# A change to a kernel

A Trainium2 kernel in Tile. Each change is traced through the code before it is run; then its result is given, and at the end why.

## The inputs

From the reference program:

~~~python
D_MODEL = 1024
BATCH = 1
SEQ = 256
DEPTH = 2
CHUNK = 64
Q_BLOCK = 128
PLE_DIM = 256
MLA_HEADS = 4
MLA_NOPE = 64
MLA_ROPE = 32
MLA_V = 64
MLA_Q_RANK = 192
MLA_KV_RANK = 128
ROPE_THETA = 10000.0
DIFF_HEADS = 4
DIFF_QK = 64
DIFF_V = 2 * DIFF_QK
SB_HEADS = 4
SB_D = 64
REL_BUCKETS = 32
REL_MAX_DIST = 128
N_EXPERTS = 16
N_GROUPS = 4
EXPERTS_PER_GROUP = N_EXPERTS // N_GROUPS
TOP_K = 2
D_EXPERT = 512
MLA_IN = MLA_Q_RANK + MLA_KV_RANK + MLA_ROPE
DIFF_IN = 2 * DIFF_HEADS * 2 * DIFF_QK + DIFF_HEADS * DIFF_V
SB_IN = 3 * SB_HEADS * SB_D
D_IN = MLA_IN + DIFF_IN + SB_IN
D_MIX = MLA_HEADS * MLA_V + DIFF_HEADS * DIFF_V + SB_HEADS * SB_D
DEEPNORM_ALPHA = (2 * DEPTH) ** 0.25
DEEPNORM_BETA = (8 * DEPTH) ** -0.25
EPS = 1e-5
NEG_INF = -1e30
GLA_HEADS = 4
GLA_DK = 128
GLA_DV = 128
GLA_QK = GLA_HEADS * GLA_DK
GLA_V = GLA_HEADS * GLA_DV
GLA_GATE_RANK = 16
GLA_GATE_NORM = 16.0
GLA_CHUNK = 64
GMLP_GROUPS = 4
GMLP_GROUP_CH = 128
GMLP_CHUNK = 128
MOBA_HEADS = 4
def setup_inputs(seed=0):
    out = dict(first_inputs(seed))
    for name, value in second_inputs(seed + 1).items():
        if name != "x":
            out[name + "_2"] = value
    return out
def setup_inputs(seed=0):
    import zlib
    import numpy as np
    out = dict(_drawn_inputs(seed))
    spreads = {}
    factors = {'mla_q_norm': 8.0,
     'mla_kv_norm': 4.767,
     'w_gate_up_2': 2.763,
     'b_gate_2': 7.772,
     'gla_norm_w_2': 27.333,
     'gmlp_ln_g_2': 51.629,
     'gmlp_ln_b_2': 48.596,
     'gmlp_b_s_2': 2.992}
    for name, (base, spread) in spreads.items():
        noise = np.random.default_rng([zlib.crc32(name.encode()), seed]).standard_normal(out[name].shape)
        drawn = base * np.exp(spread * noise) if base else spread * noise
        out[name] = __import__('jax').numpy.asarray(drawn.astype(out[name].dtype))
    for name, factor in factors.items():
        out[name] = (out[name] * factor).astype(out[name].dtype)
    return out
~~~

## The kernel

This version passes the check below. Parts that the changes do not touch are left out, as marked.

~~~python
import math
from contextlib import ExitStack
import numpy as np
import concourse.bass as bass
import concourse.tile as tile
from concourse import mybir
F32 = mybir.dt.float32
F32R = mybir.dt.float32r
BF16 = mybir.dt.bfloat16
I32 = mybir.dt.int32
AF = mybir.ActivationFunctionType
OP = mybir.AluOpType
# ... lines 13 to 15 left out
D = 1024
KD = 8
NE = 16
# ... lines 19 to 23 left out
O2 = dict(gq=0, gk=512, gv=1024, gg=1536, glr=2048, gu=2064, gvv=2576, mq=3088, mk=3600, mv=4112, gl=4624)
# ... lines 25 to 28 left out
def t5_thresholds():
    import jax
    import jax.numpy as jnp
# ... lines 32 to 37 left out
def level_order():
    tau = t5_thresholds()
    order, theta = [15], [-1e9]
    for j in range(14, -1, -1):
        order.append(j)
        theta.append(float(-tau[j] + 1))
    for j in range(1, 16):
        order.append(16 + j)
        theta.append(float(tau[j - 1]))
# ... lines 47 to 50 left out
def make_consts():
    cols = []
    def put(name, a):
        a = np.asarray(a, np.float32).reshape(128, -1)
        CONST_COLS[name] = (sum(c.shape[1] for c in cols), a.shape[1])
        cols.append(a)
# ... lines 57 to 75 left out
    half = np.arange(16, dtype=np.float32)
# ... lines 77 to 82 left out
    return np.ascontiguousarray(np.concatenate(cols, 1))
def tiled(w, cols):
    k = w.shape[0] // 128
    parts = [np.ascontiguousarray(w[:, a:b].reshape(k, 128, b - a).transpose(1, 0, 2)).reshape(-1) for a, b in cols]
    return np.concatenate(parts)
N2 = [(0, 512), (512, 1024)]
def prep(inp):
    g = {k: np.asarray(v) for k, v in inp.items()}
# ... lines 91 to 101 left out
    a["w_gate"] = np.concatenate([tiled(g["w_gate"][l, e], [(0, 512)]) for l in range(L) for e in range(NE)])
    a["w_up"] = np.concatenate([tiled(g["w_up"][l, e], [(0, 512)]) for l in range(L) for e in range(NE)])
    a["w_down"] = np.concatenate([tiled(g["w_down"][l, e], N2) for l in range(L) for e in range(NE)])
    a["ple_proj"] = np.concatenate([tiled(g["ple_proj"][l], N2) for l in range(L)])
    a["ple_gate"] = np.concatenate([tiled(g["ple_gate"][l], N2) for l in range(L)])
    a["w_in2"] = np.concatenate([tiled(g["w_in_2"][l], [(o, o + n) for _, o, n in W2_ORDER]) for l in range(L)])
# ... lines 108 to 114 left out
    a["rb"] = g["router_b"].reshape(1, 16)
    a["wgu"] = np.concatenate([g["w_gate_up_2"], g["b_gate_2"][:, None, :]], 1)
    a["wsT"] = g["gmlp_w_s_2"].transpose(0, 3, 1, 2)
    order, _ = level_order()
    rel = g["rel_bias"]
    a["lev"] = np.stack([rel[np.asarray(order)], rel[np.asarray([order[0]] + order[:-1])]])
    cols = []
    for l in range(L):
        qn = np.pad(g["mla_q_norm"][l], (0, 64)).reshape(2, 128).T
        cols += [qn, g["mla_kv_norm"][l][:, None], g["diff_subln"][l][:, None], g["gla_norm_w_2"][l][:, None],
                 g["gmlp_b_s_2"][l].T]
    a["pcol"] = np.concatenate(cols, 1)
    a["lnp"] = np.stack([np.stack([np.concatenate([g[f"ln{i}_{c}" + s][l] for c in "gb"]) for l in range(L) for i in (1, 2)])
                         for s in ("", "_2")]).reshape(8, 2048)
    a["gln"] = np.stack([np.concatenate([g["gmlp_ln_g_2"][l], g["gmlp_ln_b_2"][l]]) for l in range(L)])
    a["lam"] = np.stack([np.concatenate([g["diff_lambda_" + n][l] for n in ("q1", "k1", "q2", "k2")]) for l in range(L)])
    a["const"] = make_consts()
    return {k: np.ascontiguousarray(v) for k, v in a.items()}
PC = dict(qn=0, kvn=2, subln=3, gnw=4, bs=5)
PCW = 9
def bcast_rows(ap, n=128):
    return bass.AP(tensor=ap.tensor, offset=ap.offset, ap=[[0, n]] + [list(q) for q in ap.ap[1:]])
import bisect
def np_rearrange(m, pattern, **sizes):
    left, right = (s.strip() for s in pattern.split("->"))
    def groups(s):
        out, cur = [], None
        for tok in s.replace("(", " ( ").replace(")", " ) ").split():
            if tok == "(":
                cur = []
            elif tok == ")":
                out.append(cur)
                cur = None
            elif cur is not None:
# ... lines 149 to 152 left out
    gl, gr = groups(left), groups(right)
    size, full = dict(sizes), []
    for g, n in zip(gl, m.shape):
        known = 1
        free = None
# ... lines 158 to 162 left out
        if free is not None:
            size[free] = n // known
        full += [(a, size[a]) for a in g]
    names = [a for a, _ in full]
    v = m.reshape([n for _, n in full]).transpose([names.index(a) for g in gr for a in g])
    return v.reshape([int(np.prod([size[a] for a in g])) for g in gr])
_MIRROR = {}
SB, PS, DR = 0, 1, 2
class VT:
    count = 0
    def __init__(self, rec, pool, space, shape, dtype, name, tag, bufs, cls=None):
        self.cls = cls
        self.rec, self.pool, self.space, self.shape, self.dtype = rec, pool, space, tuple(shape), dtype
        self.name, self.tag, self.bufs, self.real = name, tag, bufs, None
        self.key = (id(pool), tag or name)
        self.left = 0
        self.free = 0.0
        self.acc = []
        rec.bufs[self.key] = bufs
        if self.shape not in _MIRROR:
            _MIRROR[self.shape] = np.arange(int(np.prod(shape)), dtype=np.int32).reshape(shape)
        self.width = int(np.prod(shape[1:]))
    def get(self):
        if self.real is None:
            kw = dict(tag=self.tag, bufs=self.bufs) if self.tag else {}
            self.real = self.pool.tile(list(self.shape), self.dtype, name=self.name, **kw)
        return self.real
class V:
    __slots__ = ("t", "m", "chain", "dtype")
    def __init__(self, t, m, chain, dtype):
        self.t, self.m, self.chain, self.dtype = t, m, chain, dtype
# ... lines 194 to 196 left out
    def __getitem__(self, k):
        return V(self.t, self.m[k], self.chain + (("i", k),), self.dtype)
    def rearrange(self, pat, **kw):
        return V(self.t, np_rearrange(self.m, pat, **kw), self.chain + (("r", (pat, kw)),), self.dtype)
    def to_broadcast(self, shape):
        return V(self.t, np.broadcast_to(self.m, shape), self.chain + (("b", shape),), self.dtype)
    def bitcast(self, dt):
        return V(self.t, self.m, self.chain + (("c", dt),), dt)
    def real(self):
        a = self.t.get()
        for k, v in self.chain:
# ... lines 208 to 211 left out
            elif k == "b":
                a = a.to_broadcast(list(v))
# ... lines 214 to 216 left out
    def region(self):
# ... lines 218 to 220 left out
        w = t.width
        z = (0,) * (self.m.ndim - 1)
        p0, p1 = int(self.m[(0,) + z]) // w, int(self.m[(-1,) + z]) // w + 1
        g = max(1, (w + 63) // 64)
        b = np.zeros(w // g + 1, np.uint8)
# ... lines 226 to 232 stand in the diff
        self.rec, self.name = rec, name
    def __getattr__(self, fn):
        return lambda *a, **k: self.rec.add(self.name, fn, a, k)
class Pool:
    def __init__(self, rec, real, space, bufs):
        self.rec, self.real, self.space, self.bufs = rec, real, space, bufs
    def tile(self, shape, dtype, name, tag=None, bufs=None, cls=None):
        t = VT(self.rec, self.real, self.space, shape, dtype, name, tag, bufs or self.bufs, cls)
        return V(t, _MIRROR[t.shape], (), dtype)
QUOTA = {"dense": 4}
ENGINES = ("tensor", "vector", "scalar", "gpsimd", "sync")
TICK = 10240 / 3
# ... lines 245 to 251 stand in the diff
        if self.sink is not None:
# ... lines 253 to 259 stand in the diff
        ins = [a for a in list(args[1:]) + [v for k, v in kw.items() if k not in ("out", "accum_out")] if isinstance(a, V)]
        outs = [a for a in outs if isinstance(a, V)]
# ... lines 262 to 268 stand in the diff
        for views, w in ((ins, False), (outs, True)):
            for v in views:
                t = v.t
                if t not in o.tiles:
                    o.tiles.append(t)
                r = v.region()
                for q, r2, w2 in t.acc:
                    if (w or w2) and q is not o and r[0] < r2[1] and r2[0] < r[1] and r[2] & r2[2]:
                        deps.add(q.i)
                if w:
                    t.acc = [x for x in t.acc if not (r[0] <= x[1][0] and x[1][1] <= r[1] and not (x[1][2] & ~r[2]))]
                t.acc.append((o, r, w))
        o.deps = deps
# ... lines 282 to 301 stand in the diff
        for o in ops:
            o.wait = len(o.deps)
            for d in o.deps:
                users[d].append(o)
        slots = {k: [0.0] * n for k, n in self.bufs.items()}
        count = {k: np.zeros(len(ops) + 1, np.int32) for k in self.bufs}
        last = {}
        for o in ops:
            for t in o.new:
                t.first = o.i
            for t in o.tiles:
# ... lines 313 to 345 stand in the diff
                    if t.cls and live.get(t.cls, 0) >= QUOTA[t.cls]:
                        return None
                    if count[t.key][front:t.first].max() >= self.bufs[t.key]:
                        return None
                f = slots[t.key]
# ... lines 351 to 366 stand in the diff
                if best is None or c < best[1] - slack:
                    best = (o, c, s)
                if c <= now + 1:
                    break
            return best
        while len(seq) < len(ops):
            best = None
            for e, lst in ready.items():
                if not lst:
                    continue
                if e not in best_of:
                    best_of[e] = pick(e)
                c = best_of[e]
                if c is not None and (best is None or c[1] < best[1]):
                    best = c
            if best is None:
                stuck = [(o.i, o.eng, o.fn, o.src, [(t.name, t.tag, len(slots[t.key])) for t in o.new]) for l in ready.values() for o in l][:20]
                raise RuntimeError(f"no order found at {len(seq)} of {len(ops)}: {stuck}")
# ... lines 385 to 391 stand in the diff
                    if t.cls:
                        live[t.cls] = live.get(t.cls, 0) + 1
                    if t.first > front:
                        count[t.key][front:t.first] += 1
                    best_of.clear()
            dur = o.dur
            if o.eng == "tensor":
                tick = int(s / TICK)
                if cols.get(tick - 1, 0.0) < 3060:
                    dur = 2 * o.dur
                cols[tick] = cols.get(tick, 0.0) + o.cols
            elif o.table and table not in o.table:
# ... lines 404 to 412 stand in the diff
            if o.nbytes:
                dma = max(dma, end + 1200.0) + o.nbytes / 345.0
                end = dma + 900.0
            o.end, o.s = end, s
            seq.append(o)
            done[o.i] = True
            if o.i == front:
                front += int(np.argmin(done[front:]))
                best_of.clear()
            for t in o.tiles:
                t.left -= 1
                t.free = max(t.free, end)
                if not t.left:
                    bisect.insort(slots[t.key], t.free + 60.0)
                    if t.cls:
                        live[t.cls] -= 1
                    best_of.clear()
            for u in users[o.i]:
                if o.nbytes:
                    r = end + 100.0
                elif u.eng != o.eng:
                    r = end + o.lat
                elif o.eng in ("vector", "scalar", "gpsimd"):
                    r = end + 130.0
                else:
                    r = end
                rtime[u.i] = max(rtime[u.i], r)
# ... lines 440 to 452 stand in the diff
        x = self.call(o.eng, o.fn, o.args, o.kw)
        DUMP.append((x.ins.name if hasattr(x, 'ins') else str(x), o.s, o.dur, o.eng, o.fn, o.i, o.src))
    def call(self, eng, fn, args, kw):
        r = lambda a: a.real() if isinstance(a, V) else a
        return getattr(getattr(self.tc.nc, eng), fn)(*[r(a) for a in args], **{k: r(v) for k, v in kw.items()})
    def run(self):
        import time
        t0 = time.time()
        seq = self.order()
        print('order', time.time() - t0, len(seq), self.span)
        with self.tc.manual_schedule():
# ... lines 464 to 470 stand in the diff
                    self.issue(o)
SLACK = {"vector": 150.0, "scalar": 150.0}
def cost(o, ins, outs):
    o.nbytes, o.cols, o.table = 0, 0.0, ()
    size = lambda v: v.m.size // v.m.shape[0]
    n = size(outs[0]) if outs else 1
    psum = any(v.t.space == PS for v in ins + outs)
    if o.fn == "dma_start":
        o.nbytes = (outs[0] if outs else ins[0]).m.size * 4
        return {"sync": 450.0, "scalar": 60.0}.get(o.eng, 1000.0), 0.0
    if o.eng == "tensor":
        if o.fn == "transpose":
            k = ins[0].shape[0]
            o.cols = 4.0 * k if False else 2.0 * k
            return 109.0 if k > 64 else 80.0, 200.0
        lhsT = o.args[1]
        m, rows = lhsT.shape[1], lhsT.shape[0] / 128
        if lhsT.dtype == F32R:
            d = max(0.4222 * n, 107.0 if m > 64 else 54.0)
        elif lhsT.dtype == BF16:
# ... lines 491 to 493 left out
        o.cols = d * 2.4 * rows
        return d, 200.0
    if o.eng == "scalar":
        if o.fn == "activation":
            o.table = TABLES.get(o.args[2].name if len(o.args) > 2 else o.kw["func"].name, ())
        d = 0.84 * n + (75.0 if psum else 95.0)
        return d + (93.0 if "accum_out" in o.kw else 0.0), 210.0
    if o.eng == "vector":
        two = o.fn in ("tensor_tensor", "tensor_add", "tensor_sub", "tensor_mul", "scalar_tensor_tensor", "bn_stats", "tensor_reduce",
                       "reciprocal")
        if o.fn in ("tensor_reduce", "bn_stats", "bn_aggr"):
            n = size(ins[0])
        if o.fn == "reciprocal":
# ... lines 507 to 510 left out
def trace_src():
    import sys
    f, out = sys._getframe(3), []
    while f is not None and len(out) < 3 and f.f_code.co_name != "build":
# ... lines 515 to 517 left out
class XT:
    def __init__(self, hi, lo):
        self.hi, self.lo = hi, lo
class HV:
    def __init__(self, f, k):
        self.f, self.k = f, k
    def __getitem__(self, key):
        _, h, n = key
        return self.f[h // 2].rearrange("p (h n) -> p h n", n=256)[0:self.k, h % 2, n]
class Model:
    def __init__(self, tc, A, ctx):
        self.nc, self.A = Recorder(tc), A
        def pool(n, kind=SB, **k):
            return Pool(self.nc, ctx.enter_context(tc.tile_pool(name=n, bufs=1, **k)), kind, 1)
        self.cp = pool("const")
        self.ring = pool("ring")
# ... lines 534 to 539 left out
    def nm(self, s):
        self.n += 1
        return f"{s}_{self.n}"
    def ps(self, name="ps", cls=None):
        return self.pp.tile([128, 512], F32, name=self.nm(name), tag="ps", bufs=8, cls=cls)
    def t2k(self, name, dt=F32, bufs=21):
        return self.work.tile([128, 512], dt, name=self.nm(name), tag="t2k", bufs=bufs)
    def sm(self, cols, name="sm", dt=F32):
        assert cols <= 64
        if cols > 16:
            return self.small.tile([128, cols], dt, name=self.nm(name), tag="sm64", bufs=6)
        return self.small.tile([128, cols], dt, name=self.nm(name), tag="sm", bufs=40)
    def x4(self, name, shape=(128, 4, 256)):
        return self.acts.tile(list(shape), F32R, name=self.nm(name), tag="x4", bufs=12)
    def xT(self, name, nt=2):
        return XT([self.x4(name) for _ in range(nt)], [self.x4(name) for _ in range(nt)])
    def htile(self, name):
        return self.acts.tile([128, 2, 1024], F32, name=self.nm(name), tag="h", bufs=2)
    def wblock(self, ap, off, kt, nb):
        nc = self.nc
        out = []
        step = min(kt, 1024 // nb)
        for c in range(0, kt, step):
            kk = min(step, kt - c)
            raw = self.ring.tile([128, 1024], F32, name=self.nm("raw"), tag="raw", bufs=5)
            hi = self.ring.tile([128, 1024], F32R, name=self.nm("whi"), tag="whi", bufs=6)
            lo = self.ring.tile([128, 1024], F32R, name=self.nm("wlo"), tag="wlo", bufs=6)
            w = kk * nb
            nc.sync.dma_start(raw[:, :w], bass.AP(tensor=ap.tensor, offset=ap.offset + off + c * nb,
                                                  ap=[[kt * nb, 128], [1, w]]))
            nc.scalar.copy(hi[:, :w], raw[:, :w])
            nc.vector.tensor_sub(lo[:, :w], raw[:, :w], hi[:, :w])
            out.append((hi[:, :w].rearrange("p (k n) -> p k n", n=nb), lo[:, :w].rearrange("p (k n) -> p k n", n=nb), c, kk))
        return out
    def mm_ops(self, x, w):
        ops = []
        for hi, lo, c, kk in w:
            for j in range(kk):
                k = c + j
                ops += [(x.hi[k // 4][:, k % 4], hi[:, j]), (x.lo[k // 4][:, k % 4], hi[:, j])]
            for j in range(kk):
                k = c + j
                ops += [(x.hi[k // 4][:, k % 4], lo[:, j])]
        return ops
    def mm_tok(self, ps, x, w, t, nb, start=True, stop=True):
        ops = self.mm_ops(x, w)
        for i, (xx, ww) in enumerate(ops):
            self.nc.tensor.matmul(ps[:, :nb], xx[:, t * 128:(t + 1) * 128], ww[:, :nb],
                                  start=start and i == 0, stop=stop and i == len(ops) - 1)
    def mm_feat(self, out, x, w, c0, m):
        ops = self.mm_ops(x, w)
        for i, (xx, ww) in enumerate(ops):
            self.nc.tensor.matmul(out, ww[:, c0:c0 + m], xx, start=(i == 0), stop=(i == len(ops) - 1))
    def split_ps(self, hi, lo, ps, scale=None):
        nc = self.nc
        if scale is None:
            nc.scalar.copy(hi, ps)
            nc.vector.tensor_sub(lo, ps, hi)
# ... lines 598 to 624 stand in the diff
        return t
    def layernorm(self, acc, resid, lnp, hnew, x, t, alpha=ALPHA):
        nc = self.nc
        tt = [self.t2k("lnt") for _ in range(2)]
        st = self.sm(12, "st")
        for n in range(2):
            sl = slice(n * 512, n * 512 + 512)
            nc.vector.scalar_tensor_tensor(tt[n], resid[:, t, sl], alpha, acc[n], op0=OP.mult, op1=OP.add)
            nc.vector.bn_stats(st[:, n * 6:n * 6 + 6], tt[n])
        mv = self.sm(2, "mv")
        nc.vector.bn_aggr(mv, st.rearrange("p (a b) -> p a b", b=6))
        rs = self.rsqrt(mv[:, 1:2], 1e-5, 1)
        for n in range(2):
# ... lines 638 to 640 left out
            nc.vector.scalar_tensor_tensor(hnew[:, t, sl], tt[n], rs, lnp[:, 1024 + n * 512:1536 + n * 512],
                                           op0=OP.mult, op1=OP.add)
            if x is not None:
                self.feat(hnew[:, t, sl], x, n, t)
    def setup(self):
        nc, A = self.nc, self.A
# ... lines 647 to 649 left out
        self.c = {k: ct[:, o:o + n] for k, (o, n) in CONST_COLS.items()}
# ... lines 651 to 663 left out
        pos = self.cp.tile([128, 2, 2], I32, name="pos")
# ... lines 665 to 672 left out
        ki = self.sm(64, "ki", I32)
# ... lines 674 to 676 left out
        c1 = float(np.float32(6.28125))
        rest = 2 * math.pi - c1
        c2 = float((np.array([rest], np.float32).view(np.uint32) & np.uint32(0xFFFFF000)).view(np.float32)[0])
        c3 = float(np.float32(rest - c2))
        r = ang
        for cc in (c1, c2, c3):
            r2 = self.sm(64, "rr")
            nc.vector.scalar_tensor_tensor(r2, kf, -cc, r, op0=OP.mult, op1=OP.add)
            r = r2
        PI, TP, LIM = math.pi, 2 * math.pi, 3.1415925
        def wrap(v):
            for cmp, sgn, lim in ((OP.is_gt, -TP, PI), (OP.is_lt, TP, -PI)):
# ... lines 689 to 698 left out
        nc.vector.tensor_scalar(rc, r, PI / 2, None, op0=OP.add)
# ... lines 700 to 707 left out
    def load_x(self):
        nc, A = self.nc, self.A
        x = self.xT("x")
        for i in range(2):
            raw = self.ring.tile([128, 4, 256], F32, name=self.nm("raw"), tag="raw", bufs=5)
            nc.sync.dma_start(raw, A["xT"][:, 4 * i:4 * i + 4])
            nc.scalar.copy(x.hi[i], raw)
            nc.vector.tensor_sub(x.lo[i], raw, x.hi[i])
# ... lines 716 to 718 left out
    def rope(self, dst, src, kind, t, heads):
# ... lines 720 to 722 left out
        s4 = src.rearrange("p h (a b) -> p h a b", a=2)
        a = self.work.tile([128, heads, 2, 16], F32, name=self.nm("ropa"), tag="rop", bufs=6)
        b = self.work.tile([128, heads, 2, 16], F32, name=self.nm("ropb"), tag="rop", bufs=6)
# ... lines 726 to 729 left out
    def attn(self, q, k, scale, mask):
# ... lines 731 to 743 left out
        mx, sm, nm = self.sm(8, "mx"), self.sm(8, "sum"), self.sm(8, "nm")
# ... lines 745 to 747 left out
        nc.vector.tensor_scalar(nm, mx, -scale, None, op0=OP.mult)
# ... lines 749 to 751 left out
        for h in range(4):
            nc.scalar.activation(p0[:, h], v0[:, h], AF.Exp, bias=nm[:, h:h + 1], scale=scale, accum_out=sm[:, h:h + 1])
# ... lines 754 to 777 left out
        ps = self.ps("pT")
# ... lines 779 to 788 left out
    def feat(self, src, x, n, t, scale=None):
# ... lines 790 to 795 left out
    def setup1(self):
        nc, A = self.nc, self.A
# ... lines 798 to 847 left out
        self.rb = self.cp.tile([128, 16], F32, name="rb")
# ... lines 849 to 863 left out
    def mixers1(self, l, x):
        nc, A = self.nc, self.A
# ... lines 866 to 954 left out
        mx, sm = self.sm(16, "dmx"), self.sm(16, "dsm")
        nm = self.sm(16, "dnm")
# ... lines 957 to 1007 left out
        for t in range(2):
# ... lines 1009 to 1030 left out
            for i in range(2):
                pv = pt.rearrange("p (a b) -> p a b", b=128)[:, 2 * i:2 * i + 2]
                ks = slice(2, 4) if i == 0 else slice(0, 2)
                self.split_ps(mixT.hi[i][:, ks, tsl], mixT.lo[i][:, ks, tsl], pv, sl1)
        w = wb(3)
        sq_, sk_ = self.t2k("sbq"), self.t2k("sbk")
        for i, (a, sc) in enumerate(((sq_, 0.125), (sk_, 1.0))):
# ... lines 1038 to 1051 left out
        for par in range(2):
# ... lines 1053 to 1057 left out
            for j in range(2):
                o = zA[par][:, j * 256:(j + 1) * 256]
                b = zB[par][:, j * 128:(j + 1) * 128]
                kk, qq = sk_[r, j * 256:(j + 1) * 256], sq_[r, j * 256:(j + 1) * 256]
                nc.tensor.matmul(o, kk[:, 0:128], qq, start=False, stop=True, skip_group_check=True)
                nc.tensor.matmul(b, kk[:, 128:256], qq[:, 128:256], start=False, stop=True, skip_group_check=True)
        zs = [(zB[0], 256), (zB[1], 256), (zA[0], 512), (zA[1], 512)]
        sp = []
        for z, n in zs:
# ... lines 1067 to 1071 left out
            nc.vector.scalar_tensor_tensor(e, z, 0.0, e, op0=OP.max, op1=OP.add)
# ... lines 1073 to 1087 left out
        self.split_ps(mixT.hi[1][:, 2:4], mixT.lo[1][:, 2:4], p.rearrange("p (a b) -> p a b", b=256))
        return mixT
    def wo_ln(self, l, h, mixT, keep_tok=True):
        nc, A = self.nc, self.A
        lnp = self.load_lnp(2 * l)
        ww = [self.wblock(A["w_o"], l * D * D + n * D * 512, 8, 512) for n in range(2)]
        hn = self.htile("h1")
        x1 = self.xT("x1")
        acc = {}
        for n in range(2):
            for t in range(2):
                acc[n, t] = self.ps("wo", "dense")
                self.mm_tok(acc[n, t], mixT, ww[n], t, 512)
        for t in range(2):
            self.layernorm([acc[0, t], acc[1, t]], h, lnp, hn, x1, t)
        return hn, x1
    def route(self, x):
        nc = self.nc
        lg = self.sm(32, "lg")
        for t in range(2):
            p = self.ps("router")
            ts = slice(t * 128, t * 128 + 128)
            for k in range(8):
                nc.tensor.matmul(p[:, 0:32], x.hi[k // 4][:, k % 4, ts], self.rw[:, k, :], start=k == 0, stop=True,
                                 skip_group_check=True)
                nc.tensor.matmul(p[:, 0:16], x.lo[k // 4][:, k % 4, ts], self.rw[:, k, 0:16], start=False, stop=True,
# ... lines 1114 to 1118 left out
        nc.vector.tensor_scalar(sc, sc, 0.5, 0.5, op0=OP.mult, op1=OP.add)
        sel = self.sm(32, "sel")
        nc.vector.tensor_tensor(sel.rearrange("p (t e) -> p t e", e=16), sc.rearrange("p (t e) -> p t e", e=16),
                                self.rb[:, None, :].to_broadcast([128, 2, 16]), op=OP.add)
# ... lines 1123 to 1135 left out
        nc.vector.scalar_tensor_tensor(s2, f1, -1e9, sel, op0=OP.mult, op1=OP.add)
# ... lines 1137 to 1147 left out
        gate, den = self.sm(32, "gate"), self.sm(2, "den")
        nc.vector.tensor_mul(gate, sc, pick)
        g3 = gate.rearrange("p (t e) -> p t e", e=16)
        nc.vector.tensor_reduce(den, g3, axis=AX.X, op=OP.add)
# ... lines 1152 to 1155 left out
        nc.tensor.matmul(p[:, 16:32], self.c["ones"], pick[:, 0:16], start=True, stop=False)
        nc.tensor.matmul(p[:, 16:32], self.c["sut"], pick[:, 16:32], start=False, stop=True)
        nc.tensor.matmul(p[:, 32:48], self.c["ones"], pick[:, 0:16], start=True, stop=False)
        nc.tensor.matmul(p[:, 32:48], self.c["ones"], pick[:, 16:32], start=False, stop=True)
        slot = self.sm(32, "slot")
        nc.vector.scalar_tensor_tensor(slot, p[:, 0:32], 1.0, pick, op0=OP.add, op1=OP.mult)
        most = self.small.tile([128, 1], I32, name=self.nm("most"), tag="most", bufs=2)
        nc.vector.tensor_reduce(most, p[:, 32:48], axis=AX.X, op=OP.max)
        return gate, slot, most
    def moe_rest(self, l, x, gate, slot, r, cap):
        nc, A = self.nc, self.A
        gr = self.sm(32, "grest")
        nc.vector.scalar_tensor_tensor(gr, slot, float(cap), gate, op0=OP.is_gt, op1=OP.mult)
        for e in range(NE):
            wg = self.wblock(A["w_gate"], (l * NE + e) * D * 512, 8, 512)
            sg = []
            for t in range(2):
                p = self.ps("rg", "dense")
                self.mm_tok(p, x, wg, t, 512)
                a = self.t2k("rg")
                nc.scalar.activation(a, p, AF.Silu)
                sg.append(a)
            wu = self.wblock(A["w_up"], (l * NE + e) * D * 512, 8, 512)
            hT = []
            for t in range(2):
                hT.append(XT(*([self.t2k("rh", F32R).rearrange("p (k t) -> p k t", t=128)] for _ in range(2))))
                p = self.ps("ru", "dense")
                self.mm_tok(p, x, wu, t, 512)
                nc.vector.scalar_tensor_tensor(sg[t], p, gr[:, t * 16 + e:t * 16 + e + 1], sg[t], op0=OP.mult, op1=OP.mult)
                self.feat(sg[t], hT[t], 0, 0)
            for n in range(2):
                wd = self.wblock(A["w_down"], ((l * NE + e) * 2 + n) * 512 * 512, 4, 512)
                for t in range(2):
                    p = self.ps("ry", "dense")
                    self.mm_tok(p, hT[t], wd, 0, 512)
                    sl = slice(n * 512, n * 512 + 512)
                    nc.vector.scalar_tensor_tensor(r[:, t, sl], p, 2.0, r[:, t, sl], op0=OP.mult, op1=OP.add)
    def ple(self, l, x, r):
        nc, A = self.nc, self.A
        ph, pl = (self.t2k(n, F32R).rearrange("p (k t) -> p k t", k=2) for n in ("pTh", "pTl"))
        raw = self.ring.tile([128, 2, 256], F32, name=self.nm("raw"), tag="raw", bufs=5)
        nc.sync.dma_start(raw, A["pT"][l])
        nc.scalar.copy(ph, raw)
        nc.vector.tensor_sub(pl, raw, ph)
        px = XT([ph], [pl])
        for n in range(2):
            w = self.wblock(A["ple_gate"], l * D * D + n * D * 512, 8, 512)
# ... lines 1203 to 1209 left out
            w = self.wblock(A["ple_proj"], l * 256 * D + n * 256 * 512, 2, 512)
            for t in range(2):
                p = self.ps("pp", "dense")
                self.mm_tok(p, px, w, t, 512)
                nc.vector.scalar_tensor_tensor(th[t], th[t], 1.0, p, op0=OP.add, op1=OP.mult)
                sl = slice(n * 512, n * 512 + 512)
                nc.vector.tensor_add(r[:, t, sl], r[:, t, sl], th[t])
    def moe(self, l, h, x, cap=CAP):
        nc, A = self.nc, self.A
        ht = XT([self.x4("hth", (128, 1024)) for _ in range(2)], [self.x4("htl", (128, 1024)) for _ in range(2)])
        for t in range(2):
            nc.scalar.copy(ht.hi[t], h[:, t])
            nc.vector.tensor_sub(ht.lo[t], h[:, t], ht.hi[t])
        gate, slot, most = self.route(x)
# ... lines 1224 to 1230 stand in the diff
        nc.vector.tensor_copy(g2[:, :, 0], gate)
        nc.vector.tensor_sub(g2[:, :, 1], gate, g2[:, :, 0])
        XG, OH = {}, {}
        def onehot(g):
            OH[g] = [self.t2k("oh", F32R).rearrange("p (e s) -> p e s", s=128) for _ in range(2)]
            for t in range(2):
                s = slot[:, t * 16 + g * 4:t * 16 + g * 4 + 4, None].to_broadcast([128, 4, 128])
                nc.vector.tensor_tensor(OH[g][t], s, self.c["iota"][:, None, :].to_broadcast([128, 4, 128]), op=OP.is_equal)
        def gather(g):
            onehot(g)
            XG[g] = [self.x4("xg", (128, 2, 4, 128)) for _ in range(4)]
            for k in range(8):
                p = self.ps("xg")
                for i, src in enumerate((ht.hi, ht.lo)):
                    for t in range(2):
                        nc.tensor.matmul(p[:, i * 256:(i + 1) * 256], src[t][:, k * 128:(k + 1) * 128],
                                         OH[g][t][:, :, 0:64], start=t == 0, stop=t == 1)
                o = XG[g][k // 2][:, k % 2].rearrange("p e (i s) -> p i e s", i=2)
                i = p.rearrange("p (i e s) -> p i e s", i=2, e=4)
                if k % 2:
                    nc.scalar.copy(o, i)
                else:
                    nc.vector.tensor_copy(o, i)
# ... lines 1254 to 1259 stand in the diff
            xg = XG[e // 4]
            p = self.ps("st")
            for t in range(2):
                nc.tensor.transpose(p[:, t * 128:(t + 1) * 128], OH[e // 4][t][:, e % 4].bitcast(F32), self.ident)
            for t in range(2):
                nc.tensor.matmul(p[:, 256:258], OH[e // 4][t][:, e % 4], g2[:, t * 16 + e, :], start=t == 0, stop=t == 1)
            st = self.t2k("st", F32R)[:, 0:256]
            nc.scalar.copy(st, p[:, 0:256])
            gw = self.sm(1, "gw")
            nc.vector.tensor_reduce(gw, p[:, 256:258], axis=AX.X, op=OP.add)
            gu = []
            for i, name in enumerate(("w_gate", "w_up")):
                w = self.wblock(A[name], (l * NE + e) * D * 512, 8, 512)
                p = self.ps("gu", "dense")
                ops = [(c + j, part[:, j]) for hi, lo, c, kk in w for part in (hi, lo) for j in range(kk)]
                for q, (k, ww) in enumerate(ops):
                    nc.tensor.matmul(p, xg[k // 2][:, k % 2, e % 4, :], ww, start=q == 0, stop=q == len(ops) - 1)
# ... lines 1277 to 1286 left out
                                     start=True, stop=True)
            sg, hid = self.t2k("sg")[:, 0:256], self.t2k("hid")[:, 0:256]
            nc.scalar.activation(sg, p[:, 0:256], AF.Silu)
            nc.vector.tensor_mul(hid, sg, p[:, 256:512])
            hT = self.t2k("hT", F32R).rearrange("p (f i s) -> p f i s", i=2, s=64)
# ... lines 1292 to 1312 stand in the diff
        hn, x1 = self.wo_ln(l, h, mixT)
        r, acc = self.moe(l, hn, x1, cap)
        lnp = self.load_lnp(2 * l + 1)
        h2 = self.htile("h2")
        x2 = self.xT("x2")
        for t in range(2):
            self.layernorm([acc[0, t], acc[1, t]], r, lnp, h2, x2, t, alpha=0.5)
        return h2, x2
    def block2(self, l, h, x, last):
        nc, A = self.nc, self.A
        off = l * D * 7696
        wat = {}
        for name, _, n in W2_ORDER:
            wat[name] = (off, n)
            off += D * n
        def wb(name):
            o, n = wat[name]
            return self.wblock(A["w_in2"], o, 8, n)
        pc = self.pcol[:, l * PCW:(l + 1) * PCW]
        gln = [self.t2k("gln") for _ in range(2)]
# ... lines 1333 to 1342 left out
        for t in range(2):
# ... lines 1344 to 1347 left out
            st = self.sm(6)
            nc.vector.bn_stats(st, v)
            mv = self.sm(2)
            nc.vector.bn_aggr(mv, st)
            rs = self.rsqrt(mv[:, 1:2], 1e-5, 1)
            nc.vector.scalar_tensor_tensor(v, v, mv[:, 0:1], gln[0], op0=OP.subtract, op1=OP.mult)
            nc.vector.scalar_tensor_tensor(v, v, rs, gln[1], op0=OP.mult, op1=OP.add)
# ... lines 1355 to 1364 left out
        for t in range(2):
# ... lines 1366 to 1369 left out
            for g in range(4):
                sl = slice(g * 128, g * 128 + 128)
                nc.vector.scalar_tensor_tensor(u[t][:, sl], p[:, sl], pc[:, PC["bs"] + g:PC["bs"] + g + 1], u[t][:, sl],
                                               op0=OP.add, op1=OP.mult)
            self.feat(u[t], bT, 0, t)
        w = wb("glr")
        lr = self.work.tile([17, 256], F32, name=self.nm("lr"), tag="lr", bufs=1)
# ... lines 1377 to 1438 left out
        at = []
        for t in range(2):
            p = self.ps("at")
# ... lines 1442 to 1457 left out
        st = []
# ... lines 1459 to 1569 left out
        acc = {}
        ww = [self.wblock(A["w_out"], l * D * D + n * D * 512, 8, 512) for n in range(2)]
# ... lines 1572 to 1580 left out
        acc = {(n, t): self.ps("ff") for n in range(2) for t in range(2)}
# ... lines 1582 to 1636 left out
~~~

## The check

Each version is built for the chip and then run in the instruction-level simulator with its race detector on. The run must end, and the outputs must be finite and agree with the reference within bounds. A version can fail by a data race, a semaphore race, a deadlock, NaN or inf, wrong values, a read of memory that it has not written, or a refusal by the build. The simulator fills memory that was never written with NaN and refuses most reads of bytes that still belong to an earlier tile. Tile gives a tile its slot at its first write; tiles of one tag take their slots in the order in which the code first writes them, while other ready work may be reordered; a deadlock over slots is found when the kernel is built. The race detector takes semaphore waits and drains, with what follows from them, as order. Queue order serves between TensorE's matmuls and transposes, except in the row-tile case below; on another engine it does not order a compute instruction's write after an earlier compute instruction's read, whatever the distance. It also counts as data races, when nothing orders them, two engines on one PSUM bank and 32-partition quadrant, reads included; two matmuls from different row tiles of one tiling mode into one bank and quadrant; and two Pool instructions in which different Q7 cores both read or both write the same 16 partitions, the cores being counted from each operand's start partition. A wait on an engine's compute instruction covers its earlier compute instructions. Most reads of SBUF or PSUM bytes last written under another tensor's name are refused, padding included.

## Change 1, to the kernel above

~~~diff
--- before.py
+++ after.py
@@ -226,7 +226,7 @@
         b[(self.m[0] % w) // g] = 1
         return p0, p1, int.from_bytes(np.packbits(b).tobytes(), "little")
 class Op:
-    __slots__ = ("i", "eng", "fn", "args", "kw", "dur", "lat", "deps", "users", "new", "tiles", "epoch", "wait", "prio", "table", "cols", "body",
+    __slots__ = ("i", "eng", "fn", "args", "kw", "dur", "lat", "deps", "users", "new", "tiles", "epoch", "room", "wait", "prio", "table", "cols", "body",
                  "nbytes", "end", "s", "src")
 class Engine:
     def __init__(self, rec, name):
@@ -245,7 +245,7 @@
 TABLES = {"Exp": ("exp", "ln"), "Tanh": ("exp",), "Ln": ("ln",), "Silu": ("silu",), "Gelu": ("gelu",), "Sin": ("sin",)}
 class Recorder:
     def __init__(self, tc):
-        self.tc, self.ops, self.bufs, self.epoch, self.prio, self.sink = tc, [], {}, 0, 0, None
+        self.tc, self.ops, self.bufs, self.sink = tc, [], {}, None
         self.tensor, self.vector, self.scalar, self.gpsimd, self.sync = (
             Engine(self, n) for n in ("tensor", "vector", "scalar", "gpsimd", "sync"))
     def add(self, eng, fn, args, kw):
@@ -253,7 +253,7 @@
             self.sink.append((eng, fn, args, kw))
             return
         o = Op()
-        o.i, o.eng, o.fn, o.args, o.kw, o.epoch, o.body = len(self.ops), eng, fn, args, kw, self.epoch, None
+        o.i, o.eng, o.fn, o.args, o.kw, o.room, o.body = len(self.ops), eng, fn, args, kw, (), None
         outs = [args[0]] if "out" not in kw else [kw["out"]]
         if kw.get("accum_out") is not None:
             outs.append(kw["accum_out"])
@@ -262,7 +262,7 @@
         self.link(o, ins, outs)
         o.dur, o.lat = cost(o, ins, outs)
         o.src = trace_src()
-        o.prio = o.i + self.prio
+        o.prio = o.i
         self.ops.append(o)
     def link(self, o, ins, outs):
         deps, o.tiles = set(), []
@@ -282,20 +282,22 @@
         o.new = [t for t in o.tiles if not t.left]
         for t in o.tiles:
             t.left += 1
-    def branch(self, value, limit, body):
+    def branch(self, value, limit, body, room):
         o = Op()
-        o.i, o.eng, o.fn, o.args, o.kw, o.epoch = len(self.ops), "all", "if", (value, limit), {}, self.epoch + 1
+        o.i, o.eng, o.fn, o.args, o.kw, o.src = len(self.ops), "branch", "if", (value, limit), {}, "branch"
         self.sink = []
         body()
         o.body, self.sink = self.sink, None
+        own = lambda x: isinstance(x, V) and not x.t.left
+        keys = {x.t.tag: x.t.key for _, _, a, k in o.body for x in list(a) + list(k.values()) if own(x)}
         ins = [value]
         for _, _, a, k in o.body:
             ins += [x for x in list(a) + list(k.values()) if isinstance(x, V) and x.t.left]
         outs = [x for _, _, a, k in o.body for x in a[:1] if isinstance(x, V) and x.t.left]
+        o.room = [(keys[tag], n) for tag, n in room.items()]
         self.link(o, ins, outs)
-        o.dur, o.lat, o.prio, o.nbytes, o.cols, o.table = 600.0, 0.0, o.i, 0, 0.0, ()
+        o.dur, o.lat, o.prio, o.nbytes, o.cols, o.table = 200.0, 0.0, o.i, 0, 0.0, ()
         self.ops.append(o)
-        self.epoch += 2
     def order(self):
         ops = self.ops
         users = [[] for _ in ops]
@@ -313,33 +315,28 @@
                 last[t] = o.i
         for t, e in last.items():
             count[t.key][t.first:e + 1] += 1
+        for o in ops:
+            for k, n in o.room:
+                count[k][o.i] += n
         done = np.zeros(len(ops) + 1, bool)
         front = 0
         held = set()
         live = {}
-        left_epoch = {}
-        for o in ops:
-            left_epoch[o.epoch] = left_epoch.get(o.epoch, 0) + 1
         clock = {e: 0.0 for e in ENGINES}
         dma, table, cols = 0.0, None, {}
-        ready = {e: [] for e in ENGINES + ("all",)}
-        epoch = min(left_epoch)
-        later = {}
+        ready = {e: [] for e in ENGINES + ("branch",)}
         rtime = [0.0] * len(ops)
         seq = []
         best_of = {}
         def push(o):
-            if o.epoch > epoch:
-                later.setdefault(o.epoch, []).append(o)
-            else:
-                bisect.insort(ready[o.eng], o, key=lambda o: o.prio)
-                best_of.pop(o.eng, None)
+            bisect.insort(ready[o.eng], o, key=lambda o: o.prio)
+            best_of.pop(o.eng, None)
         for o in ops:
             if not o.wait:
                 push(o)
         def slot_time(o):
             s = 0.0
-            for t in o.new:
+            for t in o.tiles:
                 if t in held:
                     continue
                 if t.first > front:
@@ -351,16 +348,20 @@
                 if not f:
                     return None
                 s = max(s, f[0])
+            for k, n in o.room:
+                if len(slots[k]) < n:
+                    return None
+                s = max(s, slots[k][n - 1])
             return s
         def pick(e):
             now = clock.get(e, 0.0)
             slack = SLACK.get(e, 0.0)
             best = None
             for o in ready[e][:80]:
-                s = slot_time(o) if o.new else 0.0
+                s = slot_time(o)
                 if s is None:
                     continue
-                s = max(s, rtime[o.i], max(clock.values()) if e == "all" else now)
+                s = max(s, rtime[o.i], now)
                 c = s
                 if e == "scalar" and o.table and table not in o.table:
                     c += 1500.0
@@ -385,7 +386,7 @@
             o, _, s = best
             ready[o.eng].remove(o)
             best_of.pop(o.eng, None)
-            for t in o.new:
+            for t in o.tiles:
                 if t not in held:
                     slots[t.key].pop(0)
                     held.add(t)
@@ -404,9 +405,9 @@
                 dur += 1283.0
                 table = o.table[0]
             end = s + dur
-            if o.eng == "all":
+            if o.eng == "branch":
                 for e in clock:
-                    clock[e] = end
+                    clock[e] = max(clock[e], s) + o.dur
                 best_of.clear()
             else:
                 clock[o.eng] = end
@@ -440,13 +441,6 @@
                 u.wait -= 1
                 if not u.wait:
                     push(u)
-            left_epoch[o.epoch] -= 1
-            while epoch in left_epoch and not left_epoch[epoch]:
-                del left_epoch[epoch]
-                if left_epoch:
-                    epoch = min(left_epoch)
-                    for u in later.pop(epoch, []):
-                        push(u)
         self.span = max(o.end for o in seq)
         return seq
     def issue(self, o):
@@ -464,7 +458,7 @@
             for o in seq:
                 if o.fn == "if":
                     n = self.tc.nc.values_load(o.args[0].real(), min_val=0, max_val=S)
-                    with self.tc.If(n > o.args[1]):
+                    with self.tc.If(n > o.args[1]), self.tc.manual_schedule():
                         for c in o.body:
                             self.call(*c)
                 else:
@@ -598,27 +592,25 @@
         else:
             nc.scalar.activation(hi, ps, AF.Copy if not isinstance(scale, V) else AF.Identity, scale=scale)
             nc.vector.scalar_tensor_tensor(lo, ps, scale, hi, op0=OP.mult, op1=OP.subtract)
-    def rsqrt(self, v, eps, n, mul=None):
+    def rsqrt(self, v, eps, n, mul=1.0):
         nc = self.nc
         x = self.sm(n, "rx")
-        if mul is None:
-            nc.vector.tensor_scalar(x, v, eps, None, op0=OP.add)
-        else:
-            nc.vector.tensor_scalar(x, v, mul, eps, op0=OP.mult, op1=OP.add)
+        nc.vector.tensor_scalar(x, v, mul * 2.0 ** 26, eps * 2.0 ** 26, op0=OP.mult, op1=OP.add)
         i = self.sm(n, "ri", I32)
         nc.vector.tensor_scalar(i, x.bitcast(I32), 1, None, op0=OP.logical_shift_right)
-        y = self.sm(n, "ry")
-        nc.vector.tensor_scalar(y.bitcast(I32), i, -1.0, float(0x5f3759df), op0=OP.mult, op1=OP.add)
-        for _ in range(3):
+        z = self.sm(n, "rz")
+        nc.vector.tensor_scalar(z.bitcast(I32), i, -1.0, float(0x5f3759df - 2 ** 31), op0=OP.mult, op1=OP.add)
+        for k in (3.0, 12.0, 768.0):
             a = self.sm(n, "ra")
-            nc.vector.tensor_mul(a, y, y)
-            b = self.sm(n, "rb")
-            nc.vector.tensor_mul(b, a, x)
-            nc.vector.tensor_scalar(b, b, -0.5, 1.5, op0=OP.mult, op1=OP.add)
-            y2 = self.sm(n, "ry")
-            nc.vector.tensor_mul(y2, y, b)
-            y = y2
-        return y
+            if n == 1:
+                nc.vector.scalar_tensor_tensor(a, z, x, z, op0=OP.mult, op1=OP.mult)
+            else:
+                nc.vector.tensor_mul(a, z, z)
+                nc.vector.tensor_mul(a, a, x)
+            z2 = self.sm(n, "rz")
+            nc.vector.scalar_tensor_tensor(z2, a, -k, z, op0=OP.add, op1=OP.mult)
+            z = z2
+        return z
     def load_lnp(self, row):
         t = self.acts.tile([128, 2048], F32, name=self.nm("lnp"), tag="lnp", bufs=1)
         self.nc.scalar.dma_start(t, bcast_rows(self.A["lnp"][row:row + 1]))
@@ -1224,7 +1216,8 @@
         r = self.htile("r")
         for t in range(2):
             nc.scalar.activation(r[:, t], h[:, t], AF.Copy, scale=2.0 * ALPHA)
-        nc.branch(most[0:1, 0:1], cap, lambda: self.moe_rest(l, x, gate, slot, r, cap))
+        nc.branch(most[0:1, 0:1], cap, lambda: self.moe_rest(l, x, gate, slot, r, cap),
+                  dict(raw=2, whi=4, wlo=4, t2k=10, ps=4, sm64=1))
         if cap < CAP:
             nc.vector.scalar_tensor_tensor(slot, slot, float(cap), slot, op0=OP.is_le, op1=OP.mult)
         g2 = self.small.tile([128, 32, 2], F32R, name=self.nm("g2"), tag="g2", bufs=1)
@@ -1254,6 +1247,23 @@
         gather(0)
         self.ple(l, x, r)
         acc = {(n, t): self.ps("acc") for n in range(2) for t in range(2)}
+        def down(e, st, hT):
+            ys = []
+            for n in range(2):
+                w = self.wblock(A["w_down"], ((l * NE + e) * 2 + n) * 512 * 512, 4, 512)
+                p = self.ps("y")
+                ops = [(c + j, part[:, j]) for hi, lo, c, kk in w for part in (hi, lo) for j in range(kk)]
+                for q, (k, ww) in enumerate(ops):
+                    nc.tensor.matmul(p, hT[:, k].rearrange("p i s -> p (i s)"), ww, start=q == 0, stop=q == len(ops) - 1)
+                yh, yl = self.t2k("yh", F32R), self.t2k("yl", F32R)
+                self.split_ps(yh, yl, p)
+                ys.append((yh, yl))
+            for t in range(2):
+                for n in range(2):
+                    for q in range(2):
+                        nc.tensor.matmul(acc[n, t], st[:, t * 128:(t + 1) * 128], ys[n][q], start=e == 0 and q == 0,
+                                         stop=e == NE - 1 and q == 1)
+        pend = []
         for e in range(NE):
             if e % 4 == 2 and e < 14:
                 gather(e // 4 + 1)
@@ -1292,21 +1302,10 @@
             h3 = hid.rearrange("p (f s) -> p f s", s=64)
             nc.scalar.copy(hT[:, :, 0], h3)
             nc.vector.tensor_sub(hT[:, :, 1], h3, hT[:, :, 0])
-            ys = []
-            for n in range(2):
-                w = self.wblock(A["w_down"], ((l * NE + e) * 2 + n) * 512 * 512, 4, 512)
-                p = self.ps("y")
-                ops = [(c + j, part[:, j]) for hi, lo, c, kk in w for part in (hi, lo) for j in range(kk)]
-                for q, (k, ww) in enumerate(ops):
-                    nc.tensor.matmul(p, hT[:, k].rearrange("p i s -> p (i s)"), ww, start=q == 0, stop=q == len(ops) - 1)
-                yh, yl = self.t2k("yh", F32R), self.t2k("yl", F32R)
-                self.split_ps(yh, yl, p)
-                ys.append((yh, yl))
-            for t in range(2):
-                for n in range(2):
-                    for q in range(2):
-                        nc.tensor.matmul(acc[n, t], st[:, t * 128:(t + 1) * 128], ys[n][q], start=e == 0 and q == 0,
-                                         stop=e == NE - 1 and q == 1)
+            pend.append((e, st, hT))
+            if e:
+                down(*pend.pop(0))
+        down(*pend.pop(0))
         return r, acc
     def block1(self, l, h, x, cap=CAP):
         mixT = self.mixers1(l, x)
~~~

### Trace

1. Hunks in order.
- `Op.__slots__`: adds `room`.
- `Recorder.__init__` and `add`: `epoch` and `prio` offsets are dropped; `o.room = ()`; `o.prio = o.i`.
- `branch`: engine name "branch", a `room` list of (pool key, count) from tags of the body's own tiles, cost 200.
- `order`: `count[k][o.i] += n` for room; the epoch barrier is removed; `slot_time` and slot taking run over `o.tiles`; room is tested in `slot_time`; the clock update changes.
- `run`: the `If` body is also under `manual_schedule()`.
- `rsqrt`: rewritten; `sm` tiles rx, ri, rz, ra, new constants.
- `moe`: room `raw=2, whi=4, wlo=4, t2k=10, ps=4, sm64=1`; `down(e, st, hT)` is delayed by one expert (tags raw, whi, wlo, ps, t2k, the four `acc` banks).

2. `rsqrt` scaling, if the seed were the negated estimate. Let x = v·2^26 and y = 1/sqrt(x). A step computes z2 = (x z² − k) z. With z0 = −y0: (x y0² − 3)(−y0) = y0(3 − x y0²) = 2y1. Next, (4x y1² − 12)·2y1 = −8 y1(3 − x y1²) = −16 y2. Next, (256 x y2² − 768)(−16 y2) = 4096·2·y3 = 8192 y3. As y = 2^−13/sqrt(v), the result is 1/sqrt(v). The constants agree, given a seed with the sign bit set.

3. Does the seed line produce that sign bit? The line is `tensor_scalar(z.bitcast(I32), i, -1.0, float(0x5f3759df - 2 ** 31), op0=OP.mult, op1=OP.add)`.
- 0x5f3759df = 1597463007; minus 2147483648 gives −550020641.
- For v = 1: x = 2^26, bits (127+26)·2^23 = 1283457024, i = 641728512.
- Result: −641728512 − 550020641 = −1191749153, above −2^31, so it fits in int32 with no saturation.
- As an unsigned pattern it is 2^32 − 1191749153 = 3103218143 = 2^31 + 955734495, and 955734495 = 0x5f3759df − i. The sign bit is set over the old estimate, so z0 = −y0.
- The largest possible i is about 0x3FC00000 = 1069547520; the sum is −1619568161, still in range.
- The ALU is fp32, so values near 2^30 round to 128 units of the pattern, a relative error near 1e-5 in a seed already 3.4% off. Three Newton steps take 3.4e-2 to 1.7e-3, 4.5e-6 and fp32 rounding.
The seed is right.

4. Range and operands. With eps = 1e-5, x ≥ 671. Overflow of x needs v·mul above 5e30. The product z·x·z stays near 1, 4, 256. For n == 1, `scalar_tensor_tensor(a, z, x, z)` uses x as a [128,1] fp32 SBUF pointer scalar; z, x and a all start at partition 0, which meets the same-start-partition rule in the Trainium skill, VectorE: DVE Perf Modes. Each of x, i, z, a, z2 is written by its own line before its first read. `tensor_mul(a, a, x)` is exactly in place. Tiles per call fall from 12 to 9 of tag sm (40 slots). Callers that pass `mul=None` explicitly would break `mul * 2.0 ** 26`; the two printed callers pass no `mul`, others are left out.

5. `down` order, run by hand. e=0: pend=[0], no call. e=1: pend=[0,1], down(0). e=8: down(7). e=15: down(14), then the final `down(*pend.pop(0))` gives 15. Every expert runs once, in order. `start=e == 0 and q == 0` uses the parameter e, so each `acc[n, t]`, a bank of its own, starts on expert 0 and stops on 15. The accumulations all write the same region, so `link` chains them in order. `l` and `acc` are closed over and do not change within the call.

6. Does the delay run out of slots in program order? `st` and `hT` of expert e now live across expert e+1: two more t2k tiles. During down(e): st, hT for two experts (4), yh, yl twice (4), OH up to 4 tiles: 12 of 21. PSUM: `acc` is first written in down(0), 4 banks; y takes up to 2, st, gu and the folding tile are short-lived; 4 remain of 8. Ring tags are used one block at a time in program order. `sm` gate and slot (sm64) are unchanged. The totals fit.

7. Room keys. `own` selects tiles with `left == 0`, that is tiles first met in the body: grest (32 columns, sm64), raw, whi, wlo, ps, t2k. All six tags in the dict are present, so `keys[tag]` resolves. `x`, `r`, `gate`, `slot` have `left > 0`; `r` is in `outs` since it is `a[:1]` of the final `scalar_tensor_tensor`.

8. Is the room enough for the body? `wblock(.., 8, 512)` has step 2, four chunks: 4 whi and 4 wlo. Both t=0 and t=1 read all four, so exactly 4 are needed at once, and 4 are reserved. In body order all reads of `wg` precede the first write of `wu`, so wu chunk 0 can wait for wg chunk 0 to release. raw is released after its copy and subtract: 2 suffice. t2k: sg 2, hT 4, plus what `feat` takes (left out): within 10. ps: one dense tile plus `feat`'s: within 4. sm64: grest plus `feat` or none: 1. With the inner `manual_schedule()` the body keeps program order, which avoids a slot cycle only if that order itself fits the slots.

9. With the epoch barrier gone, which ops may cross the `If`? `ple` updates `r[:, t, sl]` after the branch: `link` records the branch as a writer of those regions, so ple's adds depend on it, and the branch depends on the `activation` that fills `r`. `scalar_tensor_tensor(slot, slot, float(cap), slot ...)` writes `slot`, which the branch reads in `ins`: dependency recorded. Ops moved ahead (g2, onehot, gathers, weight loads, expert work) only read shared tiles or write new ones. The order issued respects `link`, and Tile derives semaphores from the issued order.

10. Can later ops take the branch's room and block it for ever? A tile with `t.first > front` is refused when `count[t.key][front:t.first].max() >= bufs`; the span includes the branch index, where room is counted. For whi: count 4 there, so at most 2 later tiles are hoisted; raw 3, ps 4, t2k 11. `slot_time` then requires `len(slots[k]) >= n`. At the branch index program-order live tiles are few (sm64: gate, slot, plus 1 of 6). `slot_time` over `o.tiles` skips `held` tiles, and covers a later writer of a tile that is issued ahead of the tile's first op in program order. The order is found. How Tile allocates tiles inside an `If` while outer tiles of the same tag are live is builder code that is not printed; the Trainium skill does not say.

11. Weighing. The `rsqrt` arithmetic closes in steps 2 to 4, the delayed `down` in 5 and 6, data order in 9. The riskiest new point is slot allocation in the `If` body with hoisted whi, wlo and ps tiles live, closed by `if len(slots[k]) < n: return None` and the room counts of step 8, which are exact for whi and wlo. A slot deadlock at build is the residual risk. The forecast is a pass.

Verdict before the run: it passes the check (chance of passing: 66 in 100).

### Result

The version deadlocked.

~~~text
DeadlockException: Deadlock detected!
Tile raw_408_1984 (needed by I-1979, BassTileConditionalBlock from kernel.py::461) is waiting for a slot of tag 'raw' of pool 'ring' (bufs=5); only 1 of that tag's slots is held (by raw_1257_1654), but this control-flow block can't start until as many are free as its body uses.
If the tiles on a line above must be live at the same time, raise bufs= for their tag or give some of them another tag.
  line 1632, in kernel: with tile.TileContext(nc) as tc:
~~~

## Trying a fix

The message says that the block needing `raw_408_1984` cannot start although only `raw_1257_1654` holds one of the five `raw` slots: four are free, so its body uses all five. `moe` reserves `raw=2`, a count of tiles live at once, and the body's blocks write far more `raw` tiles, likely in turn over every slot. By the name counter, `raw_1257` comes from a weight load after the body. The removed epoch barrier kept such loads behind the branch. Now `count` lets three go first, and `len(slots[k]) < n` passes with one held. The call's `whi=4`, `wlo=4`, `ps=4`, `t2k=10` carry the same slip. A repair must reserve, per tag, as many slots as the body has tiles, up to those not held across the branch. Counting in `branch` and `order` also covers tags that left-out lines use.

~~~diff
--- before.py
+++ after.py
@@ -283,5 +283,5 @@
         for t in o.tiles:
             t.left += 1
-    def branch(self, value, limit, body, room):
+    def branch(self, value, limit, body):
         o = Op()
         o.i, o.eng, o.fn, o.args, o.kw, o.src = len(self.ops), "branch", "if", (value, limit), {}, "branch"
@@ -289,11 +289,10 @@
         body()
         o.body, self.sink = self.sink, None
-        own = lambda x: isinstance(x, V) and not x.t.left
-        keys = {x.t.tag: x.t.key for _, _, a, k in o.body for x in list(a) + list(k.values()) if own(x)}
+        own = {x.t for _, _, a, k in o.body for x in list(a) + list(k.values()) if isinstance(x, V) and not x.t.left}
         ins = [value]
         for _, _, a, k in o.body:
             ins += [x for x in list(a) + list(k.values()) if isinstance(x, V) and x.t.left]
         outs = [x for _, _, a, k in o.body for x in a[:1] if isinstance(x, V) and x.t.left]
-        o.room = [(keys[tag], n) for tag, n in room.items()]
+        o.room = [(key, sum(t.key == key for t in own)) for key in {t.key for t in own}]
         self.link(o, ins, outs)
         o.dur, o.lat, o.prio, o.nbytes, o.cols, o.table = 200.0, 0.0, o.i, 0, 0.0, ()
@@ -317,4 +316,5 @@
             count[t.key][t.first:e + 1] += 1
         for o in ops:
+            o.room = [(k, min(n, self.bufs[k] - int(count[k][o.i]))) for k, n in o.room]
             for k, n in o.room:
                 count[k][o.i] += n
@@ -1217,6 +1217,5 @@
         for t in range(2):
             nc.scalar.activation(r[:, t], h[:, t], AF.Copy, scale=2.0 * ALPHA)
-        nc.branch(most[0:1, 0:1], cap, lambda: self.moe_rest(l, x, gate, slot, r, cap),
-                  dict(raw=2, whi=4, wlo=4, t2k=10, ps=4, sm64=1))
+        nc.branch(most[0:1, 0:1], cap, lambda: self.moe_rest(l, x, gate, slot, r, cap))
         if cap < CAP:
             nc.vector.scalar_tensor_tensor(slot, slot, float(cap), slot, op0=OP.is_le, op1=OP.mult)
~~~

At the branch every slot of `raw`, `whi`, `wlo`, `ps` and `t2k` that program order leaves free is now free, as behind the old barrier, and later tiles of these tags are refused until it has been issued. `sm64` still needs one beside `gate` and `slot`. The cap at the free slots keeps the order search solvable. What remains is a second fault that the build error hid: a body in fixed order, or a race from work moved across the `If`. A pass is likelier than not. Chance of passing: 77 in 100.

The patched version passed the check.

The passing run bears out reserving as many slots as the body has tiles, up to those free. The patched version was not run on a chip. The patch cures the fault for the check; no hunk was tested alone. It gives up issuing, ahead of the `If`, any later op that first uses a tile of `raw`, `whi`, `wlo`, `ps` or `t2k`, where program order holds none of that tag's slots otherwise; later weight loads and gathers are among them. "comes from a weight load" is wrong: counting names points to the `pT` load in `ple`, likely, as `feat` is left out. "must" is too strong: tags of their own for the body's tiles, which the message suggests, could also serve where memory allows.

## Why change 1 failed

The deciding rule comes from the message, not from a skill page: a conditional block cannot start until as many slots are free as its body uses. `room` steers the recorder alone; Tile's demand follows from the body, whose 12 `raw` tiles per expert come to 192, so that it uses all five slots. In the passing kernel `if o.epoch > epoch` held every later op back, so no later tile held a slot when the block started.

On a chip. The build stops while the instructions are being ordered, so no program exists and nothing reaches a chip.

The trace in hindsight. Step 8 went wrong: "raw is released after its copy and subtract: 2 suffice". It counted tiles live at once and assumed that Tile admits the block on that count. The body's `raw` tiles were never counted against `bufs=5`.

Step 10 derived that up to 3 later `raw` tiles may be hoisted over the branch, which is the failing condition, then left Tile's allocation inside an `If` open. Step 11 still called the risk "closed by `if len(slots[k]) < n: return None`". The patched version keeps that line and passes: the line was sound, but its `n` was too small. Step 11's "exact for whi and wlo" rests on the same count of tiles live at once: 4 of each, where the body allocates 192 of each against `bufs=6`.

Step 9 checked hoisted ops for data order only, not for slots held across the block, and step 8's claim that the inner `manual_schedule()` "avoids a slot cycle" covers only the inside of the body, and there only as far as the program order itself fits the slots: `manual_schedule()` fixes an order and frees no slot. Step 9 also listed onehot, gathers and expert work among the ops moved ahead; where `cap < CAP` they depend on the `slot` write that step 9 itself places behind the branch.

The `rsqrt` numbers recount correctly, and both `rsqrt` and the delayed `down` stand unchanged in the patched version, which passed.

To carry over. When a change lets ops cross a `tc.If` whose body allocates tiles of a shared tag, count the body's tiles against `bufs` and look for outer tiles of that tag, not used in the body, that the issued order first writes before the block and last uses after it; the block can start only if the slots they leave free are as many as its body uses. A reservation in the kernel's own scheduler does not set how many slots Tile demands; the order it yields has to leave at least that many free when the block starts.
